# A change to a kernel

A Trainium2 kernel in raw Bass. Each change is traced through the code before it is run; then its result is given, and at the end why.

## The inputs

From the reference program:

~~~python
D_MODEL = 2048
BATCH = 1
SEQ = 256
DEPTH = 2
CHUNK = 64
EPS = 1e-6
D_MIX = D_MODEL
D_LRU = D_MIX // 2
LRU_BLOCKS = 16
LRU_BLOCK = D_LRU // LRU_BLOCKS
CONV_WIDTH = 4
LRU_C = 8.0
HEAD_DIM = 64
N_Q_HEADS = (D_MIX - D_LRU) // HEAD_DIM
N_KV_HEADS = 2
Q_PER_KV = N_Q_HEADS // N_KV_HEADS
Q_DIM = N_Q_HEADS * HEAD_DIM
KV_DIM = N_KV_HEADS * HEAD_DIM
IN_COLS = 2 * D_LRU + Q_DIM + 2 * KV_DIM
WINDOW = 128
WINDOW_CHUNKS = WINDOW // CHUNK
S5_GROUP = 16
S5_GROUPS = D_MODEL // S5_GROUP
S5_STATE = 64
D_FF = 4 * D_MODEL
N_EVEN = (DEPTH + 1) // 2
N_ODD = DEPTH // 2
NEG_INF = -1e30
kernel_name = "hybrid_rglru_swa_sink_s5_trunk"
~~~

The reference program's inputs, by name, type and shape:

~~~text
x: float32 [1, 256, 2048]
mix_norm_e: float32 [1, 2048]
w_in_e: float32 [1, 2048, 3328]
conv_w: float32 [1, 4, 1024]
conv_b: float32 [1, 1024]
lru_wa: float32 [1, 16, 64, 64]
lru_ba: float32 [1, 1024]
lru_wx: float32 [1, 16, 64, 64]
lru_bx: float32 [1, 1024]
lru_lambda: float32 [1, 1024]
q_gain: float32 [1, 64]
k_gain: float32 [1, 64]
sinks: float32 [1, 16]
w_out_e: float32 [1, 2048, 2048]
mix_norm_o: float32 [1, 2048]
s5_lam_re: float32 [1, 128, 64]
s5_lam_im: float32 [1, 128, 64]
s5_log_step: float32 [1, 128]
s5_b_re: float32 [1, 128, 64, 16]
s5_b_im: float32 [1, 128, 64, 16]
s5_c_re: float32 [1, 128, 16, 64]
s5_c_im: float32 [1, 128, 16, 64]
s5_d: float32 [1, 2048]
w_glu: float32 [1, 2048, 4096]
ffn_norm: float32 [2, 2048]
w_up: float32 [2, 2048, 8192]
w_down: float32 [2, 8192, 2048]
~~~

## The kernel

This version passes the check below. Parts that the changes do not touch are left out, as marked.

~~~python
from contextlib import ExitStack, contextmanager
import math
import concourse.bass as bass
from concourse import mybir
F32 = mybir.dt.float32
F32R = mybir.dt.float32r
ACT = mybir.ActivationFunctionType
ALU = mybir.AluOpType
AX = mybir.AxisListType
P = 128
D = 2048
L = 256
KC = D // P
# ... lines 14 to 18 left out
HD = 64
# ... lines 20 to 29 left out
TPC = 4
SH = 16
CT = 4
NC4 = L // CT
NSLOT = 5
S_IN, S_OUT, S_DIR, S_COS, S_SIN, S_ALL = 0, 512, 1024, 1280, 1536, 2048
# ... lines 36 to 58 left out
    def __init__(self, sem, value=0):
        self.sem, self.start, self.count, self.seen = sem, value, 0, 0
# ... lines 61 to 69 left out
    def wait(self, eng, n=1):
# ... lines 71 to 86 left out
def trunk_kernel(nc, x, mix_norm_e, w_in_e, conv_w, conv_b, lru_wa, lru_ba, lru_wx, lru_bx, lru_lambda,
# ... lines 88 to 90 left out
    ctx = ExitStack()
    with ctx:
        def sb(name, shape, dt=F32, on=ctx):
            return on.enter_context(nc.sbuf_tensor(name, shape, dt))
        def sem(name):
            return ctx.enter_context(nc.semaphore(name))
# ... lines 97 to 99 left out
        xT = sb("xT", [P, KC, L])
        with ExitStack() as o:
            slot = sb("slot", [P, NSLOT - 1, S_ALL], on=o)
        A1 = sb("A1", [P, KC, 2 * L], F32R)
        with ExitStack() as o:
            xc = sb("xc", [P, LC, L], on=o)
            lr = sb("lr", [P, LC, L], on=o)
            s5w = sb("s5w", [P, 20, NT], on=o)
            prow = sb("prow", [N_PCOL, P], on=o)
            prow2 = sb("prow2", [N_PCOL2, P], on=o)
            lrow = sb("lrow", [P, P], on=o)
            srow = sb("srow", [1, 2 * NT + 2 * LC], on=o)
        A2 = sb("A2", [P, KC, 2 * L], F32R)
        raw = sb("raw", [P, NU, UK, TW])
        Wh = sb("Wh", [P, NU, UK, TW], F32R)
        Wl = sb("Wl", [P, NU, UK, TW], F32R)
        with ExitStack() as o:
            xin = sb("xin", [P, 2, D], on=o)
        with ExitStack() as o:
            bc = sb("bc", [P, 2, 2, KC * HD], on=o)
            lamp = sb("lamp", [P, 2, NT, CT], on=o)
# ... lines 121 to 127 stand in the diff
        with ExitStack() as o:
            us = sb("us", [P, KC, TPC, NC4], on=o)
            us2 = sb("us2", [P, 4, TPC, NC4], on=o)
            ab = sb("ab", [P, 2, 2, TPC, 2, NC4], on=o)
            zb = sb("zb", [P, 2, TPC, 2, NC4], on=o)
            pp = sb("pp", [P, 2, 2, TPC, 2, NC4 + 1], on=o)
            yb = sb("yb", [P, 2, TPC, NC4], on=o)
            yt = sb("yt", [P, 3, L], on=o)
            uc = sb("uc", [P, 2, 2, CT, NC4], on=o)
            rss = sb("rss", [P, NC4], on=o)
        with ExitStack() as o:
            lt = sb("lt", [P, LC, L], on=o)
        qT = sb("qT", [P, LC, L])
        kvT = sb("kvT", [P, 2, L])
        with ExitStack() as o:
            li = sb("li", [P, LC, L], on=o)
        xb = sb("xb", [P, LC, L + 3])
        gT = sb("gT", [P, LC, L])
        wax = sb("wax", [P, 2, LC, P])
        with ExitStack() as o:
            la = sb("la", [P, LC, L], on=o)
        pb = sb("pb", [P, 2, NCH, P])
        pt = sb("pt", [P, 2, NCH, P])
        kd = sb("kd", [P, NKV, L])
        vw = sb("vw", [P, 3, P])
        rsel = sb("rsel", [NH, NH, HD])
        cross = sb("cross", [P, 2, 2, L])
        sq = sb("sq", [P, 2, L])
        ss = sb("ss", [P, 2, L])
        rs = sb("rs", [P, L])
# ... lines 158 to 163 stand in the diff
        hsel = sb("hsel", [P, 34])
        pcol = sb("pcol", [P, N_PCOL])
        pcol2 = sb("pcol2", [P, N_PCOL2])
        lcol = sb("lcol", [P, 2, NT])
        scol = sb("scol", [P, NT + LC])
        rot1 = sb("rot1", [P, 2, NT])
        rot4 = sb("rot4", [P, 2, NT])
        rho = sb("rho", [P, NT])
        rho4 = sb("rho4", [P, NT])
        lam = sb("lam", [P, 2, NT])
        coef = sb("coef", [P, 2, NT])
        dcol = sb("dcol", [P, NT])
        idm = sb("idm", [P, SH])
        jm = sb("jm", [P, CT])
        ls = sb("ls", [P, 6, LC])
        am = sb("am", [P, 2, 6, NCH])
        ps = ctx.enter_context(nc.psum_tensor("ps", [P, 4, 512], F32))
        px = ctx.enter_context(nc.psum_tensor("px", [P, 4, 512], F32))
        x_loaded = [sem(f"x_loaded{i}") for i in range(4)]
        gain_loaded = sem("gain_loaded")
        x_copied = sem("x_copied")
# ... lines 185 to 220 left out
        dve_seq = sem("dve_seq")
# ... lines 222 to 234 left out
        lru_h = sem("lru_h")
        lru_y = sem("lru_y")
        qk_sq = sem("qk_sq")
        qk_sum = sem("qk_sum")
        qk_var = sem("qk_var")
        qk_root = sem("qk_root")
        qk_norm = sem("qk_norm")
        qk_wide = sem("qk_wide")
        q_normed = sem("q_normed")
        kd_ready = sem("kd_ready")
        v_t = sem("v_t")
        v_ready = sem("v_ready")
        scored = sem("scored")
        maxed = sem("maxed")
        expd = sem("expd")
        probs = sem("probs")
        p_t = sem("p_t")
        p_copied = sem("p_copied")
        att_o = sem("att_o")
        d_zero = sem("d_zero")
        d_loaded = sem("d_loaded")
# ... lines 256 to 262 stand in the diff
        kx_ready = sem("kx_ready")
        wout_ready = sem("wout_ready")
        uc_ready = sem("uc_ready")
        pp_zero = sem("pp_zero")
        rss_ready = sem("rss_ready")
        us_ready = sem("us_ready")
        s5_v = sem("s5_v")
        s5_rot = sem("s5_rot")
        s5_z = sem("s5_z")
        s5_rho = sem("s5_rho")
        s5_g = sem("s5_g")
        s5_p = sem("s5_p")
        s5_y = sem("s5_y")
        s5_ge = sem("s5_ge")
        s5_hi = sem("s5_hi")
        zeroed = sem("zeroed")
        out_t = sem("out_t")
        out_c = sem("out_c")
        block = ctx.enter_context(nc.Block())
        braw = bc[:, 0].rearrange("p k (j h) -> p k j h", h=SH)
        craw = bc[:, 1].rearrange("p k (c n) -> p k c n", c=KC)
        kshift = bc.rearrange("p w k (c n) -> p (w k) c n", c=KC)
        kdir = stg.rearrange("p b (c n) -> p (b c) n", n=TPC * HD)
        identg = ident.rearrange("p (t g h) -> p g t h", t=TPC, g=2)
# ... lines 287 to 297 stand in the diff
            return px[:, 2, 0:L].rearrange("p (t n) -> p t n", t=TPC)
        def rho_bank():
            return px[:, 1, :].rearrange("p (t k n) -> p t k n", t=TPC, k=2)
        def g_bank():
            return px[:, 3, :].rearrange("p (t k n) -> p t k n", t=TPC, k=2)
        def glu_unit(u):
            s, h = divmod(u, 2)
            return s, (P_GLU + h) % 2
        def slot_of(c):
            return slot[:, c % NSLOT, :] if c % NSLOT < NSLOT - 1 else slot_last[:, :]
        def cos_of(c):
            return slot_of(c)[:, S_COS:S_SIN].rearrange("p (t n) -> p t n", t=TPC).unsqueeze(2)\
                .to_broadcast([P, TPC, 2, NC4])
        def sin_of(c):
            return slot_of(c)[:, S_SIN:S_ALL].rearrange("p (t k n) -> p t k n", t=TPC, k=2)
        root18 = pb[0:NH, 0].rearrange("p n q -> p (n q)")[:, 0:L]
        def squares_of(j, c):
            return pt[:, j % 2].rearrange("p n q -> p (n q)")[:, c * L:c * L + L]
        def wide_root(half):
            return px[:, half // 2, (half % 2) * L:(half % 2) * L + L]
        def out_before(j):
            return {6: range(5), 7: range(5, 6), 8: range(6, 8)}[j]
        def sum_bank(n):
            return px[:, 0 if n == 3 else 3, 0:L]
        def prepared_at(c):
            return 4 + 41 * c // 15
# ... lines 324 to 336 left out
        def _(sp):
# ... lines 338 to 370 left out
            for k, w in enumerate((lru_wa, lru_wx)):
                for h in range(2):
                    half = slice(64 * h, 64 * h + 64)
# ... lines 374 to 407 left out
            for c in range(KC):
                sp.wait_ge(s5_ge, c + 1)
                sp.dma_start(y_d[c].rearrange("(t q) (j n) -> (q j) t n", t=TPC, j=CT), yb[:, c % 2])\
# ... lines 411 to 433 left out
        def _(pe):
            mm = nc.tensor.matmul
            pe.wait_ge(consts, 1)
            pe.wait_ge(gain_loaded, 16)
            nc.tensor.transpose(px[:, 3, 0:KC], prow[0:KC, :], ident[0:KC, 0:KC]).then_inc(gain_t, 1)
            def channels_major(i):
# ... lines 440 to 443 left out
                for c in range(2):
                    for a in range(2):
                        last = nc.tensor.transpose(px[:, i % 3, c * L + a * P:c * L + a * P + P],
                                                   xin[:, a, bass.ts(2 * i + c, P)], ident[:, :])
                last.then_inc(xt_done, 1)
            def first_unit(u):
# ... lines 450 to 452 left out
                for t in range(2):
                    for c in range(UK):
                        k = s * UK + c
                        cols = slice(t * P, t * P + P)
                        wide = lambda: mm(ps[:, 2 * h + t, :], Wh[:, u % NU, c, cols], A1[:, k, :],
                                          start=(k == 0), stop=(k == KC - 1))
                        half = lambda: mm(ps[:, 2 * h + t, 0:L], Wl[:, u % NU, c, cols], A1[:, k, 0:L],
# ... lines 460 to 467 left out
            def pair(g, d, A, ready=None, base=0, per_unit=0, turn=0, beside=None):
# ... lines 469 to 471 left out
                for s in range(NU):
# ... lines 473 to 475 left out
                    for t in range(2):
                        for c in range(UK):
                            n = s * UK + c
                            k = (n + turn * UK) % KC
                            cols = slice(t * P, t * P + P)
                            wide = lambda: mm(ps[:, b + t, :], Wh[:, s, c, cols], A[:, k, :],
                                              start=(n == 0), stop=(n == KC - 1))
                            half = lambda: mm(ps[:, b + t, 0:L], Wl[:, s, c, cols], A[:, k, 0:L],
# ... lines 484 to 493 left out
            def channel_sum(n):
                pe.wait_ge(squared, 8 * n)
                mm(sum_bank(n), ones[:, :], ss[:, 0], start=True, stop=False)
                mm(sum_bank(n), ones[:, :], ss[:, 1], start=False, stop=True).then_inc(rms_sum, 1)
# ... lines 498 to 501 left out
            def parameters():
                pe.wait_ge(gain_ready, 1)
                pe.wait_ge(par_loaded, 16 * N_PAR)
                row = px[:, 3]
                nc.tensor.transpose(row[:, 0:N_PCOL], prow[:, :], ident[0:N_PCOL, 0:N_PCOL])
                nc.tensor.transpose(row[:, 120:120 + N_PCOL2], prow2[:, :], ident[0:N_PCOL2, 0:N_PCOL2])
                nc.tensor.transpose(row[:, 146:146 + P], lrow[:, :], ident[:, :])
                steps = srow[0:1, 0:2 * NT].rearrange("a (j g) -> a g j", g=2)
                snk = srow[0:1, 2 * NT:].rearrange("a (j g) -> a g j", g=2)
                for g in range(2):
                    mm(row[64 * g:64 * g + 64, 274:274 + NT], ones[0:1, 0:64], steps[:, g], start=True, stop=True)
                    last = mm(row[64 * g:64 * g + 64, 274 + NT:274 + NT + LC], ones[0:1, 0:64], snk[:, g],
# ... lines 514 to 531 left out
            for a in range(2):
                last = mm(sum_bank(1)[:, bass.ts(a, P)], ones[:, :], sq[:, a, 0:P], start=True, stop=True)
            last.then_inc(rms_sum, 1)
            def head_sums(j):
                pe.wait_ge(qk_sq, j + 1)
                for c in range(2 if j < 4 else 1):
                    i = 2 * j + c
                    last = mm(px[0:NH, 3, L:2 * L], hsel[:, 16 - 2 * i:16 - 2 * i + NH], squares_of(j, c),
# ... lines 540 to 547 left out
            def values():
                for w in range(3):
                    last = nc.tensor.transpose(px[:, 2, w * P:w * P + P], kvT[:, 1, w * CH:w * CH + P], ident[:, :])
                last.then_inc(v_t, 1)
            def widen(i, half):
                return mm(px[:, half // 2, (half % 2) * L:(half % 2) * L + L],
                          rsel[:, 2 * i:2 * i + 2, :].rearrange("p h n -> p (h n)"), root18[:, :],
                          start=True, stop=True)
            def scores(i):
# ... lines 557 to 561 left out
                for n in range(NCH):
                    for h in range(2):
                        half = slice(64 * h, 64 * h + 64)
                        k0 = max(n - 1, 0) * CH
                        nk = P if n else CH
                        last = mm(px[half, i % 2, n * P:n * P + nk], qT[half, i, n * CH:n * CH + CH],
                                  kd[half, i // 4, k0:k0 + nk], start=True, stop=True)
                last.then_inc(scored, 1)
            def transpose_probs(i):
# ... lines 571 to 573 left out
                for n in range(NCH):
                    nk = P if n else CH
                    last = nc.tensor.transpose(px[0:nk, 2, n * P:n * P + P], pb[:, i % 2, n, 0:nk], ident[:, :])
                last.then_inc(p_t, 1)
            def weigh_values(i):
# ... lines 579 to 581 left out
                for n in range(NCH):
                    for h in range(2):
                        nk = P if n else CH
                        last = mm(px[64 * h:64 * h + 64, 3, n * CH:n * CH + CH],
# ... lines 586 to 588 left out
            def gates(c):
# ... lines 590 to 595 left out
                for k in range(2):
                    last = mm(px[:, c % 2, k * L:k * L + L], wax[:, k, c, :], xc[:, c, :], start=True, stop=True)
# ... lines 598 to 611 left out
                    pe.wait_ge(kd_ready, 1)
                    widen(LC - 1, 7).then_inc(qk_wide, 1)
                i, odd = divmod(n - ATT0, 2)
                if not odd and 0 <= i < LC:
                    scores(i)
                if not odd and 0 <= i - 2 < LC:
                    transpose_probs(i - 2)
                if odd and 0 <= i - 2 < LC:
                    weigh_values(i - 2)
                if 0 <= n - GATE0 < LC:
                    gates(n - GATE0)
            for g in range(P_XB, P_OUT):
                pair(g, g % 2, A1, beside=lambda s: beside((g - P_XB) * NU + s))
            pair(P_OUT, P_OUT % 2, A2, turn=2, ready=a2_ready, base=0, per_unit=4)
            double_pairs(pe, 7, lambda j, d: pair(j + (P_OUT + 1), (P_OUT + 1 + d) % 2, A2, turn=2), last=1)
            def s5_c_columns(c):
                if c == 0:
                    pe.wait_ge(bc_loaded, 64)
                if c >= 1:
                    pe.wait_ge(ct_ready, c)
                for k in range(2):
# ... lines 633 to 668 stand in the diff
                    if quarter0 and isinstance(j, int) and j == 0:
                        channel_sum(norm)
                def down(j, d, q=0):
                    pair(q * 16 + j + (g0 + 8), (g0 + d) % 2, A2, a2_ready, q * 8 + a2_at, 2)
                if hook:
                    for q in range(QTR - 1):
                        for j in range(8):
                            up(j, j % 2, q, q == 0)
                            hook(q * 16 + j)
                        for j in range(8):
                            down(j, j % 2, q)
                            hook(q * 16 + 8 + j)
                else:
                    double_pairs(pe, 8, up, first=2)
                    double_pairs(pe, 8, down)
                    with pe.Fori(1, QTR - 1) as q:
                        double_pairs(pe, 8, lambda j, d: up(j, d, q, False))
                        double_pairs(pe, 8, lambda j, d: down(j, d, q))
                double_pairs(pe, 8, lambda j, d: up(j, d, QTR - 1, False))
                def last_down(j, d):
                    if last_hook and isinstance(j, int):
# ... lines 690 to 693 left out
            def s5_in(c):
# ... lines 695 to 698 left out
                for t in range(TPC):
                    for k in range(2):
                        for g in range(2):
                            own = slice(64 * g, 64 * g + 64)
                            n = S_IN + (2 * t + k) * HD
                            last = mm(v_bank()[own, t, k, :], slot_of(c)[own, n:n + HD], us2[own, c % 4, t, :],
                                      start=True, stop=True)
                last.then_inc(s5_v, 1)
            def s5_out(c):
# ... lines 708 to 711 left out
                for t in range(TPC):
                    for g in range(2):
                        own = slice(64 * g, 64 * g + 64)
                        mm(y_bank()[own, t, :], direct[own, t], us2[own, c % 4, t, :], start=True, stop=False)
                    for k, w, m in ((0, 0, 0), (0, 1, 1), (1, 1, 0), (1, 0, 1)):
                        for g in range(2):
                            own = slice(64 * g, 64 * g + 64)
                            n = S_OUT + (2 * t + k) * HD
                            last = mm(y_bank()[own, t, :], slot_of(c)[own, n:n + HD], pp[own, c % 2, w, t, m, 0:NC4],
# ... lines 721 to 724 left out
            def glu_piece(n):
# ... lines 726 to 732 left out
                for c in range(UK):
                    k = s * UK + c
                    cols = slice(t * P, t * P + P)
                    wide = lambda: mm(ps[:, 2 * d + t, :], Wh[:, u % NU, c, cols], A2[:, k, :],
                                      start=(k == 0), stop=(k == KC - 1))
                    half = lambda: mm(ps[:, 2 * d + t, 0:L], Wl[:, u % NU, c, cols], A2[:, k, 0:L],
# ... lines 739 to 760 left out
            def frames_major(i):
# ... lines 762 to 764 left out
                for a in range(2):
                    for c in range(2):
                        last = nc.tensor.transpose(px[:, i % 2, (2 * a + c) * P:(2 * a + c + 1) * P],
                                                   xT[:, 2 * i + c, a * P:a * P + P], ident[:, :])
# ... lines 769 to 775 left out
        def _(act):
            fn = nc.scalar.activation
# ... lines 778 to 784 left out
            act.preload_act_table(ACT.Copy)
            def split(g, s):
# ... lines 787 to 789 left out
                fn(Wh[:, s], raw[:, s], ACT.Copy).then_inc(hi_split, 1)
            def cross_terms(d):
                fn(cross[:, d], ps[:, 2 * d:2 * d + 2, L:2 * L], ACT.Copy).then_inc(crossed, 1)
# ... lines 793 to 802 left out
            def rms():
                act.preload_act_table(ACT.Sqrt)
                var.wait(act)
                root.inc(fn(rs[:, :], nv[:, :], ACT.Sqrt))
            def operand_from_x(j, col):
                xf.wait(act)
                for c in range(2):
                    last = fn(A1[:, bass.ds(j * 2 + c, 1), 0:L], xT[:, bass.ds(j * 2 + c, 1), :], ACT.Copy,
                              scale=gain(j * 2 + (col + c)))
                hi.inc(last)
            act.wait_ge(gain_ready, 1)
            for i in range(KC // 2):
                act.wait_ge(xt_done, i + 1)
                src = px[:, i % 3, :].rearrange("p (c t) -> p c t", c=2)
                fn(xT[:, 2 * i:2 * i + 2, :], src, ACT.Copy).then_inc(x_copied, 1)
                for c in range(2):
                    last = fn(A1[:, 2 * i + c, 0:L], src[:, c], ACT.Copy, scale=gain(G_MIX0 + 2 * i + c))
# ... lines 820 to 823 left out
            for a in range(2):
                if a:
                    act.wait_ge(x_squares, a)
                fn(la.rearrange("p c t -> p (c t)"), xin[:, a, :], ACT.Square, accum_out=xsq[:, a:a + 1]).then_inc(x_squares, 1)
# ... lines 828 to 837 left out
            fn(s5w[:, 0, :], scol[:, 0:NT], ACT.Exp).then_inc(s5_exp, 1)
            pair(2, 0)
            act.wait_ge(s5_arg, 2)
            fn(s5w[:, 7, :], s5w[:, 1, :], ACT.Exp)
            fn(s5w[:, 8, :], s5w[:, 6, :], ACT.Tanh, scale=0.5)
            fn(ls[:, 1, :], ls[:, 0, :], ACT.Exp, scale=-1.0)
            fn(s5w[:, 4, :], s5w[:, 4, :], ACT.Sin)
            fn(s5w[:, 5, :], s5w[:, 5, :], ACT.Sin).then_inc(s5_exp, 1)
            pair(3, 1)
            pair(4, 0)
            def softmax_exp(i):
# ... lines 849 to 852 left out
                for n in range(NCH):
                    nk = P if n else CH
                    fn(pb[:, d, n, 0:nk], px[:, d, n * P:n * P + nk], ACT.Exp, bias=am[:, d, 1, n:n + 1],
                       scale=HD ** -0.5, accum_out=am[:, d, 2, n:n + 1])
                fn(am[:, d, 3, :], am[:, d, 1, :], ACT.Exp, bias=scol[:, NT + i:NT + i + 1]).then_inc(expd, 1)
            def copy_probs(i):
                d = i % 2
                act.wait_ge(p_t, i + 1)
                fn(pt[0:64, d, 0, :], px[0:64, 2, 0:P], ACT.Copy)
                fn(pt[:, d, 1:NCH, :], px[:, 2, P:NCH * P].rearrange("p (n q) -> p n q", n=NCH - 1), ACT.Copy)\
                    .then_inc(p_copied, 1)
            def attended(i):
# ... lines 865 to 867 left out
                hi.inc(fn(A2[:, LC + i, 0:L], px[:, 3, 0:L], ACT.Copy))
            def gates(c):
                act.wait_ge(gates_mm, c + 1)
                fn(lr[:, c], px[:, c % 2, 0:L], ACT.Sigmoid, bias=pcol2[:, C_BA + c:C_BA + c + 1])
                fn(li[:, c], px[:, c % 2, L:2 * L], ACT.Sigmoid, bias=pcol2[:, C_BX + c:C_BX + c + 1])\
                    .then_inc(gates_sg, 1)
            def beside(n):
                if n == SLOT_ROOT:
                    act.wait_ge(qk_var, 1)
                    fn(root18[:, :], nv[0:NH, :], ACT.Sqrt).then_inc(qk_root, 1)
# ... lines 878 to 890 left out
                if n == GATE0 + LC:
                    act.wait_ge(gates_sg, LC)
                    act.wait_ge(lru_sp, 1)
                    for c in range(LC):
                        fn(lt[:, c], lr[:, c], ACT.Tanh, scale=ls[:, 4, c:c + 1])
                if n == GATE0 + LC + 1:
                    for c in range(LC):
                        fn(lr[:, c], lr[:, c], ACT.Exp, scale=ls[:, 5, c:c + 1]).then_inc(lru_a, 1)
            for g in range(P_XB, P_OUT):
                pair(g, g % 2, beside=lambda s: beside((g - P_XB) * NU + s))
            for c in range(0, LC, 4):
                act.wait_ge(lru_m2, c // 4 + 1)
                fn(lt[:, c:c + 4], lt[:, c:c + 4], ACT.Sqrt).then_inc(lru_m, 1)
            act.wait_ge(g_ready, 4)
            for c in range(0, LC, 4):
                fn(gT[:, c:c + 4], gT[:, c:c + 4], ACT.Gelu_apprx_tanh).then_inc(lru_h, 1)
            for c in range(LC):
                act.wait_ge(lru_y, c + 1)
                hi.inc(fn(A2[:, c, 0:L], gT[:, c], ACT.Copy))
# ... lines 910 to 913 left out
            def store_frames(j):
                for i in out_before(j):
                    act.wait_ge(out_t, i + 1)
                    fn(xin.rearrange("p a (i d) -> p a i d", i=8)[:, :, i, :],
                       px[:, i % 2, :].rearrange("p (a d) -> p a d", a=2), ACT.Copy).then_inc(out_c, 1)
            def mlp(g0, final, hook=None, last_hook=None):
                def up(j, d, q=0, quarter0=True, beside=None):
# ... lines 921 to 924 left out
                    hi.inc(fn(A2[:, bass.ds(j * 2, 2), 0:L], cross[:, c], ACT.Copy))
# ... lines 926 to 933 left out
                else:
                    double_pairs(act, 8, up, (hi, 2), (hid, 2), first=2)
                    double_pairs(act, 8, down)
                    with trips(act, QTR - 2, (hi, 8), (hid, 8)) as q:
                        double_pairs(act, 8, lambda j, d: up(j, d, q + 1, False), (hi, 2), (hid, 2))
                        double_pairs(act, 8, lambda j, d: down(j, d, q + 1))
                double_pairs(act, 8, lambda j, d: up(j, d, QTR - 1, False), (hi, 2), (hid, 2))
                xf.skip(8 * (QTR - 1))
                if not final:
                    for j in range(8):
                        down(j, j % 2, QTR - 1, beside=lambda s: last_hook(j, s))
                    last_hook(8, 2)
                else:
                    def last_down(j, d):
                        if isinstance(j, int):
                            store_frames(j)
                        down(j, d, QTR - 1, nxt=not (isinstance(j, int) and j == 7))
                    double_pairs(act, 8, last_down, last=2)
                    store_frames(8)
            def s5_c_columns(c):
                act.wait_ge(ct_mm, c + 1)
# ... lines 955 to 972 stand in the diff
                    i, b = j - 1, (j - 1) % 2
                    xf.wait(act)
                    if i == 0:
                        act.wait_ge(kd_stored, 16)
                    if i >= 2:
                        act.wait_ge(u_stored[b], 16 * (i // 2))
                    for k in range(2):
                        last = fn(uc[:, b, k], xT[:, 2 * i + k, :].rearrange("p (n j) -> p j n", j=CT), ACT.Copy,
                                  scale=gain(G_MIX1 + 2 * i + k))
                    last.then_inc(uc_ready, 1)
                    act.wait_ge(uc_ready, i + 1)
                    act.dma_start(u_d[2 * i:2 * i + 2].rearrange("c p f -> p c f"),
                                  uc[:, b].rearrange("p c j n -> p c (j n)")).then_inc(u_stored[b], 16)
            mlp(P_MLP0, False, prepare, scaled_input)
            def s5_decay(c):
                if c == 0:
                    fn(rho_bank()[:, :, :, 0], ones[:, 0:2 * TPC].rearrange("p (t k) -> p t k", t=TPC), ACT.Copy, scale=0.0)
                else:
                    act.wait_ge(s5_g, c)
                fn(rho_bank()[:, :, :, 1:NC4],
                   rho4[:, steps_of(c)].unsqueeze(2).unsqueeze(3).to_broadcast([P, TPC, 2, NC4 - 1]), ACT.Copy)\
                    .then_inc(s5_rho, 1)
            def s5_gelu(c):
# ... lines 996 to 998 left out
                fn(yb[:, c % 2], y_bank(), ACT.Gelu_apprx_tanh).then_inc(s5_ge, 1)
            def s5_high(c):
                act.wait_ge(y_loaded[c % 3], 16 * (c // 3 + 1))
                fn(A2[:, c, 0:L], yt[:, c % 3, :], ACT.Copy).then_inc(s5_hi, 1)
# ... lines 1003 to 1018 left out
            def glu_gate(j, c):
                act.wait_ge(pair_read, j + (P_GLU + 1))
                gate.inc(fn(cross[:, c], cross[:, c], ACT.Sigmoid))
                xf.wait(act)
                for k in range(2):
                    last = fn(A1[:, bass.ds(j + (k - 1), 1), 0:L], xT[:, bass.ds(j + (k - 1), 1), :], ACT.Copy,
                              scale=gain(j + (G_FF1 + k - 1)))
# ... lines 1026 to 1045 left out
        def _(dve):
# ... lines 1047 to 1052 left out
            def link(ins):
                seq.inc(ins)
                seq.again(dve)
# ... lines 1056 to 1058 left out
            def parameters():
                dve.wait_ge(par_t, 1)
                row = px[:, 3]
# ... lines 1062 to 1066 left out
                nc.vector.tensor_reduce(jm[:, :], ident.rearrange("p (a j) -> p j a", j=CT), AX.X, ALU.add)
                link(nc.vector.tensor_reduce(idm[:, :], ident.rearrange("p (g h j) -> p j h g", g=2, j=CT)[:, CT - 1], AX.X,
# ... lines 1069 to 1072 left out
            nc.vector.tensor_copy(pcol[:, 0:KC], px[:, 3, 0:KC]).then_inc(gain_ready, 1)
            dve.wait_ge(gain_ready, 1)
            for i in range(KC // 2):
                hi.wait(dve)
                dve.wait_ge(x_copied, i + 1)
                src = px[:, i % 3, :].rearrange("p (c t) -> p c t", c=2)
# ... lines 1079 to 1100 left out
            rs2 = rs[:, :].unsqueeze(1).to_broadcast([P, 2, L])
# ... lines 1102 to 1226 left out
            for half in range(2):
                ts(sq[:, half, 0:P], ident[:, :], xsq[:, half:half + 1], None, ALU.mult).then_inc(squared, 4)
# ... lines 1229 to 1236 left out
            link(tt(qT[:, 0:4], qT[:, 0:4], rs[:, :].unsqueeze(1).to_broadcast([P, 4, L]), ALU.mult))
# ... lines 1238 to 1245 left out
            def softmax_max(i):
                d = i % 2
                dve.wait_ge(scored, i + 1)
                s = px[:, d, :].rearrange("p (n k) -> p n k", n=NCH)
                nc.vector.reduce_max(am[:, d, 0, 0:1], s[:, 0, 0:CH], AX.X)
                link(nc.vector.reduce_max(am[:, d, 0, 1:NCH], s[:, 1:NCH], AX.X))
                link(ts(am[:, d, 0, :], am[:, d, 0, :], HD ** -0.5, scol[:, NT + i:NT + i + 1], ALU.mult, ALU.max))
                ts(am[:, d, 1, :], am[:, d, 0, :], -1.0, None, ALU.mult).then_inc(maxed, 1)
            def softmax_norm(i):
# ... lines 1255 to 1258 left out
                tt(pb[:, d, 0, 0:CH], pb[:, d, 0, 0:CH], am[:, d, 4, 0:1].to_broadcast([P, CH]), ALU.mult)
                tt(pb[:, d, 1:NCH], pb[:, d, 1:NCH], am[:, d, 4, 1:NCH].unsqueeze(2).to_broadcast([P, NCH - 1, P]),
                   ALU.mult).then_inc(probs, 1)
            def attended(i):
                hi.wait(dve)
                tt(A2[:, LC + i, L:2 * L], px[:, 3, 0:L], A2[:, LC + i, 0:L].bitcast(F32), ALU.subtract)\
# ... lines 1265 to 1267 left out
            def beside(n):
# ... lines 1269 to 1272 left out
                if n == SLOT_SUM:
                    dve.wait_ge(qk_sum, 5)
                    ts(nv[0:NH, :], px[0:NH, 3, L:2 * L], 1.0 / HD, EPS, ALU.mult, ALU.add).then_inc(qk_var, 1)
                    dve.wait_ge(v_t, 1)
                    nc.vector.tensor_copy(vw[:, :, :], px[:, 2, 0:3 * P].rearrange("p (w n) -> p w n", w=3))\
# ... lines 1278 to 1309 left out
                if n == GATE0 + LC + 1:
                    for c in range(0, LC, 4):
                        h = slice(c, c + 4)
# ... lines 1313 to 1320 left out
            for c in range(0, LC, 4):
                h = slice(c, c + 4)
# ... lines 1323 to 1339 left out
            def mlp(g0, final, hook=None):
# ... lines 1341 to 1346 left out
                    hi.wait(dve)
                    k = bass.ds(j * 2, 2)
                    tt(A2[:, k, L:2 * L], cross[:, c], A2[:, k, 0:L].bitcast(F32), ALU.subtract).then_inc(a2_ready, 1)
                def down(j, d, q=0, nxt=True, beside=None):
                    c = (g0 + d) % 2
                    pair(q * 16 + j + (g0 + 8), c, nxt=nxt, beside=beside)
                    residual(j, c)
                if hook:
                    for q in range(QTR - 1):
                        for j in range(8):
                            up(j, j % 2, q, q == 0, beside=lambda s: hook(q * 16 + j, s))
                        for j in range(8):
                            down(j, j % 2, q, beside=lambda s: hook(q * 16 + 8 + j, s))
                else:
                    double_pairs(dve, 8, up, (hi, 2), (seq, 2), first=2)
                    double_pairs(dve, 8, down)
                    with trips(dve, QTR - 2, (hi, 8), (seq, 8)) as q:
                        double_pairs(dve, 8, lambda j, d: up(j, d, q + 1, False), (hi, 2), (seq, 2))
                        double_pairs(dve, 8, lambda j, d: down(j, d, q + 1))
                double_pairs(dve, 8, lambda j, d: up(j, d, QTR - 1, False), (hi, 2), (seq, 2))
                double_pairs(dve, 8, lambda j, d: down(j, d, QTR - 1,
                                                       nxt=not (final and isinstance(j, int) and j == 7)), last=2)
            def prepare(n, s):
                for c in range(KC):
# ... lines 1371 to 1377 stand in the diff
                frames = rs.rearrange("p (n j) -> p j n", j=CT)[:, j]
                if j == 0:
                    link(ts(rss[:, :], frames, jm[:, 0:1], None, ALU.mult))
                else:
                    last = stt(rss[:, :], frames, jm[:, j:j + 1], rss[:, :], ALU.mult, ALU.add)
                    if j < CT - 1:
                        link(last)
            last.then_inc(rss_ready, 1)
            def s5_rotate(c):
                dve.wait_ge(s5_v, c + 1)
                if c >= 2:
                    dve.wait_ge(s5_z, c - 1)
                tt(ab[:, c % 2, 0], v_bank(), cos_of(c), ALU.mult)
                tt(ab[:, c % 2, 1], v_bank(), sin_of(c), ALU.mult).then_inc(s5_rot, 1)
            def s5_scan(c):
                dve.wait_ge(s5_z, c + 1)
                dve.wait_ge(s5_rho, c + 1)
                if c >= 1:
                    dve.wait_ge(s5_p, c)
                nc.vector.tensor_tensor_scan(px[:, 3, :], px[:, 1, :], zb[:, c % 2].rearrange("p t k n -> p (t k n)"),
                                             0.0, ALU.mult, ALU.add).then_inc(s5_g, 1)
# ... lines 1399 to 1412 left out
            def glu_gate(j, c):
                gate.wait(dve)
                link(tt(cross[:, c], cross[:, c], cross[:, 1 - c], ALU.mult))
                xs = xT[:, bass.ds(j - 1, 2), :].rearrange("p c (n i) -> p c i n", i=CT)
                tt(xs, xs, cross[:, c].rearrange("p c (i n) -> p c i n", i=CT), ALU.add).then_inc(x_final, 1)
# ... lines 1418 to 1435 left out
        def _(pool):
# ... lines 1437 to 1439 left out
            def link(ins):
                seq.inc(ins)
                seq.again(pool)
            link(nc.gpsimd.memset(ident[:, :], 0.0))
# ... lines 1444 to 1447 left out
            nc.gpsimd.affine_select(out=ident[:, :], in_=ident[:, :], compare_op=ALU.not_equal, fill=1.0, base=0,
# ... lines 1449 to 1464 left out
            for col, src in ((C_QG, q_gain), (C_KG, k_gain)):
                for h in range(2):
                    pool.dma_start(prow2[col:col + 1, h * HD:h * HD + HD], src).then_inc(par_loaded, 16)
# ... lines 1468 to 1472 left out
            nc.gpsimd.tensor_copy(rsel[:, :, :], ident[0:NH, 0:NH].unsqueeze(2).to_broadcast([NH, NH, HD]))\
# ... lines 1474 to 1485 left out
            for j in range(4):
                c = slice(2 * j, 2 * j + 2)
                pool.wait_ge(xb_ready, j + 1)
                def column(k):
                    return pcol[:, k + 2 * j:k + 2 * j + 2].unsqueeze(2).to_broadcast([P, 2, L])
# ... lines 1491 to 1504 left out
            for k, s5_b in enumerate((s5_b_re, s5_b_im)):
                pool.dma_start(braw[:, k], s5_b[0].rearrange("(j g) p h -> (g p) j h", g=2)).then_inc(bc_loaded, 16)
            for k, s5_c in enumerate((s5_c_re, s5_c_im)):
# ... lines 1508 to 1510 left out
            pool.dma_start(dcol[CT - 1::CT, :], s5_d[0].rearrange("(t q) -> q t", q=2 * SH), allow_slow_non_contiguous=True)\
                .then_inc(d_loaded, 16)
            nc.gpsimd.memset(stg[:, :, S_DIR:S_COS], 0.0).then_inc(d_zero, 1)
            norm_squares(2, 0)
            def product(out_re, out_im, a, b):
                shape = lambda n: t4[:, n, 0:TPC].rearrange("p t h j -> p (t h j)")[:, 0:NT]
                link(tt(shape(0), a[0], b[0], ALU.mult))
                link(tt(shape(1), a[1], b[1], ALU.mult))
                link(tt(shape(2), a[0], b[1], ALU.mult))
                link(tt(shape(3), a[1], b[0], ALU.mult))
                link(tt(out_re, shape(0), shape(1), ALU.subtract))
                link(tt(out_im, shape(2), shape(3), ALU.add))
            def power(i):
                return [lamp[:, k, :, i - 1] for k in range(2)]
            def weight(j):
                return [ep[:, k, :, j] for k in range(2)]
            pool.wait_ge(s5_small, 1)
            for k in range(2):
                link(nc.gpsimd.tensor_copy(power(1)[k], lam[:, k, :]))
                link(nc.gpsimd.tensor_copy(weight(CT - 1)[k], coef[:, k, :]))
            product(*power(2), power(1), power(1))
            product(*power(3), power(2), power(1))
            product(*power(4), power(2), power(2))
            for i in range(1, CT):
                product(*weight(CT - 1 - i), weight(CT - 1), power(i))
            pool.wait_ge(bc_loaded, 64)
# ... lines 1537 to 1543 stand in the diff
                link(tt(t4[:, 0], braws[0], weights[0], ALU.mult))
                link(tt(t4[:, 1], braws[1], weights[1], ALU.mult))
                link(tt(t4[:, 2], braws[0], weights[1], ALU.mult))
                link(tt(t4[:, 3], braws[1], weights[0], ALU.mult))
                tt(bp[:, c % 2, 0], t4[:, 0], t4[:, 1], ALU.subtract)
                tt(bp[:, c % 2, 1], t4[:, 2], t4[:, 3], ALU.add).then_inc(bp_ready, 1)
                if c >= 2:
                    pool.wait_ge(kx_ready, c - 1)
                tt(kd1[:, c % 2], idm[:, :].unsqueeze(1).to_broadcast([P, TPC, SH]),
                   dcol[:, steps_of(c)].unsqueeze(2).to_broadcast([P, TPC, SH]), ALU.mult).then_inc(kd1_ready, 1)
            def turns(c):
                if c >= 2:
                    pool.wait_ge(stg_stored[c % 2], 16 * (c // 2))
                cos = stg[:, c % 2, S_COS:S_SIN].rearrange("p (t n) -> p t n", t=TPC)
                sin = stg[:, c % 2, S_SIN:S_ALL].rearrange("p (t k n) -> p t k n", t=TPC, k=2)
                half = t4.rearrange("p w t h j -> p w (t h j)")
                tmp = [half[:, w, 0:TPC * NC4 // 2].rearrange("p (t n) -> p t n", t=TPC) for w in range(4)]
                tt_copy = nc.gpsimd.tensor_copy
                tt_copy(cos[:, :, 0], rot4[:, 0, steps_of(c)])
                link(tt_copy(sin[:, :, 0, 0], rot4[:, 1, steps_of(c)]))
                n = 1
                while n < NC4:
                    c0, s0 = cos[:, :, 0:n], sin[:, :, 0, 0:n]
                    ct_, st_ = [v[:, :, n - 1:n].to_broadcast([P, TPC, n]) for v in (cos, sin[:, :, 0])]
                    link(tt(tmp[0][:, :, 0:n], c0, ct_, ALU.mult))
                    link(tt(tmp[1][:, :, 0:n], s0, st_, ALU.mult))
                    link(tt(tmp[2][:, :, 0:n], s0, ct_, ALU.mult))
                    link(tt(tmp[3][:, :, 0:n], c0, st_, ALU.mult))
                    tt(cos[:, :, n:2 * n], tmp[0][:, :, 0:n], tmp[1][:, :, 0:n], ALU.subtract)
                    link(tt(sin[:, :, 0, n:2 * n], tmp[2][:, :, 0:n], tmp[3][:, :, 0:n], ALU.add))
                    n *= 2
                link(nc.gpsimd.tensor_scalar(sin[:, :, 1], sin[:, :, 0], -1.0, None, ALU.mult))
# ... lines 1576 to 1582 stand in the diff
                link(tt(t4[:, 1], cs[1], ls_[1], ALU.mult))
                link(tt(t4[:, 2], cs[1], ls_[0], ALU.mult))
                link(tt(t4[:, 3], cs[0], ls_[1], ALU.mult))
                tt(to[:, :, 0], t4[:, 0], t4[:, 1], ALU.add)
                tt(to[:, :, 1], t4[:, 2], t4[:, 3], ALU.subtract).then_inc(wout_ready, 1)
            def store(c):
# ... lines 1589 to 1601 stand in the diff
            pool.wait_ge(kx_ready, KC)
            for i in range(CT):
                for j in range(i + 1):
                    pool.dma_start(kshift[j::CT, i], kx[CT - 1 - i + j::CT]).then_inc(kd_shifted, 16)
            for b in range(2):
                pool.wait_ge(stg_stored[b], 16 * (KC // 2))
            pool.wait_ge(kd_shifted, 16 * 10)
            for i in range(CT):
                last = nc.gpsimd.tensor_copy(kdir.rearrange("p c (n i) -> p i c n", i=CT)[:, i], kshift[:, i])
            link(last)
            pool.dma_start(par_d[:, :, S_DIR:S_COS].rearrange("c p n -> p c n"), kdir).then_inc(kd_stored, 16)
            pool.wait_ge(kd_stored, 16)
            nc.gpsimd.memset(pp[:, :, :, :, :, 0:1], 0.0).then_inc(pp_zero, 1)
            def input_rows(i):
                b = i % 2
                pool.wait_ge(u_stored[b], 16 * (i // 2 + 1))
                if i >= 2:
                    pool.wait_ge(u_loaded[b], 16 * (i // 2))
                pool.dma_start(us[:, 2 * i:2 * i + 2].rearrange("p c t n -> p (c t) n"),
                               u_d[2 * i:2 * i + 2].rearrange("c (t q) (j n) -> (q j) (c t) n", t=TPC, j=CT))\
                    .then_inc(u_loaded[b], 16)
            pool.wait_ge(rms_sum, 2)
# ... lines 1624 to 1631 left out
            def s5_input(c):
# ... lines 1633 to 1636 left out
                tt(us2[:, c % 4], us[:, c], rss[:, :].unsqueeze(1).to_broadcast([P, TPC, NC4]), ALU.mult).then_inc(us_ready, 1)
# ... lines 1638 to 1661 left out
def kernel(**inputs):
# ... lines 1663 to 1672 left out
    for i, (shape, dtype) in enumerate(_OUTS):
# ... lines 1674 to 1679 left out
~~~

## The check

Each version is built for the chip and then run in the instruction-level simulator with its race detector on. The run must end, and the outputs must be finite and agree with the reference within bounds. A version can fail by a data race, a semaphore race, a deadlock, NaN or inf, wrong values, a read of memory that it has not written, or a refusal by the build. The simulator fills memory that was never written with NaN and refuses most reads of bytes that still belong to an earlier tile.

## Change 1, to the kernel above

~~~diff
--- before.py
+++ after.py
@@ -121,7 +121,6 @@
             ep = sb("ep", [P, 2, NT, CT], on=o)
             t4 = sb("t4", [P, 4, TPC, SH, CT], on=o)
             bp = sb("bp", [P, 2, 2, TPC, SH, CT], on=o)
-            ct = sb("ct", [P, 2, 2, TPC, SH], on=o)
             stg = sb("stg", [P, 2, S_ALL], on=o)
             kx = sb("kx", [P, KC, TPC * SH], on=o)
             kd1 = sb("kd1", [P, 2, TPC, SH], on=o)
@@ -158,6 +157,8 @@
         nv = sb("nv", [P, L])
         nw = sb("nw", [P, L])
         xsq = sb("xsq", [P, 2])
+        with ExitStack() as o:
+            cti = sb("cti", [P, 2, TPC, HD + 2 * SH], on=o)
         slot_last = sb("slot_last", [P, S_ALL])
         ident = sb("ident", [P, P])
         ones = sb("ones", [P, P])
@@ -256,7 +257,7 @@
         ct_mm = sem("ct_mm")
         ct_ready = sem("ct_ready")
         bp_ready = sem("bp_ready")
-        win_mm = sem("win_mm")
+        cti_ident = sem("cti_ident")
         win_ready = sem("win_ready")
         kd1_ready = sem("kd1_ready")
         k_mm = sem("k_mm")
@@ -287,11 +288,11 @@
         def steps_of(c):
             return slice(TPC * c, TPC * c + TPC)
         def win_bank():
-            return px[:, 0, :]
+            return px[:, 0:2, 0:4 * (HD + SH)].rearrange("p b (t n) -> p b t n", t=2)
         def ct_bank():
             return px[:, 2, 0:2 * HD].rearrange("p (k n) -> p k n", k=2)
-        def k_bank():
-            return px[:, 1, 0:HD].rearrange("p (t h) -> p t h", t=TPC)
+        def ct_of(c, k):
+            return cti[:, c % 2, :, k * (HD + SH):k * (HD + SH) + SH]
         def v_bank():
             return px[:, 0, :].rearrange("p (t k n) -> p t k n", t=TPC, k=2)
         def y_bank():
@@ -633,36 +634,29 @@
                     for g in range(2):
                         last = mm(ct_bank()[64 * g:64 * g + 64, k, :], craw[:, k, c, :], identg[:, g], start=True, stop=True)
                 last.then_inc(ct_mm, 1)
-            def s5_b_rows(c):
+            def s5_rows_and_kernels(c):
                 pe.wait_ge(bp_ready, c + 1)
+                pe.wait_ge(ct_ready, c + 1)
+                if c == 0:
+                    pe.wait_ge(cti_ident, 2)
                 if c >= 1:
                     pe.wait_ge(win_ready, c)
-                for t in range(TPC):
-                    for k in range(2):
-                        for g in range(2):
-                            own = slice(64 * g, 64 * g + 64)
-                            n = (2 * t + k) * HD
-                            last = mm(win_bank()[own, n:n + HD], bp[own, c % 2, k, t].rearrange("p h j -> p (h j)"),
-                                      ident[own, own], start=True, stop=True)
-                last.then_inc(win_mm, 1)
-            def s5_kernels(c):
-                pe.wait_ge(ct_ready, c + 1)
-                if c >= 1:
                     pe.wait_ge(kx_ready, c)
                 for t in range(TPC):
                     for k in range(2):
                         for g in range(2):
                             own = slice(64 * g, 64 * g + 64)
-                            last = mm(k_bank()[own, t, :], bp[own, c % 2, k, t].rearrange("p h j -> p (h j)"),
-                                      ct[own, c % 2, k, t, :], start=(k == 0), stop=(k == 1))
+                            n = k * (HD + SH)
+                            last = mm(win_bank()[own, t // 2, t % 2, n:n + HD + SH],
+                                      bp[own, c % 2, k, t].rearrange("p h j -> p (h j)"),
+                                      cti[own, c % 2, t, k * SH:k * SH + HD + SH], start=True, stop=True)
                 last.then_inc(k_mm, 1)
             def prepare(n):
                 for c in range(KC):
                     if n == prepared_at(c):
                         s5_c_columns(c)
-                        s5_b_rows(c)
                     if n == prepared_at(c) + 1:
-                        s5_kernels(c)
+                        s5_rows_and_kernels(c)
             def mlp(g0, a1_at, a1_unit, a2_at, norm, last_hook=None, hook=None):
                 def up(j, d, q=0, quarter0=True):
                     pair(q * 16 + j + g0, (g0 + d) % 2, A1, a1_ready, a1_at, a1_unit)
@@ -955,18 +949,20 @@
                 if c >= 2:
                     act.wait_ge(wout_ready, c - 1)
                     act.wait_ge(k_mm, c - 1)
-                fn(ct[:, c % 2, 0].rearrange("p t h -> p (t h)"), ct_bank()[:, 0], ACT.Copy)
-                fn(ct[:, c % 2, 1].rearrange("p t h -> p (t h)"), ct_bank()[:, 1], ACT.Copy, scale=-1.0)\
-                    .then_inc(ct_ready, 1)
+                for k, sign in enumerate((1.0, -1.0)):
+                    last = fn(ct_of(c, k), ct_bank()[:, k].rearrange("p (t h) -> p t h", t=TPC), ACT.Copy, scale=sign)
+                last.then_inc(ct_ready, 1)
             def s5_b_rows(c):
-                act.wait_ge(win_mm, c + 1)
+                act.wait_ge(k_mm, c + 1)
                 if c >= 2:
                     act.wait_ge(stg_stored[c % 2], 16 * (c // 2))
-                fn(stg[:, c % 2, S_IN:S_OUT], win_bank(), ACT.Copy).then_inc(win_ready, 1)
+                fn(stg[:, c % 2, S_IN:S_OUT].rearrange("p (b t n) -> p b t n", b=2, t=2),
+                   win_bank()[:, :, :, SH:SH + 2 * HD], ACT.Copy).then_inc(win_ready, 1)
             def prepare(n, s):
                 for c in range(KC):
                     if n == prepared_at(c) + 1 and s == 1:
                         s5_c_columns(c)
+                    if n == prepared_at(c) + 2 and s == 1:
                         s5_b_rows(c)
             def scaled_input(j, s):
                 if j >= 1 and s == 2:
@@ -1371,7 +1367,10 @@
                     if n == prepared_at(c) + 2 and s == 1:
                         dve.wait_ge(k_mm, c + 1)
                         dve.wait_ge(kd1_ready, c + 1)
-                        tt(kx[:, c].rearrange("p (t h) -> p t h", t=TPC), k_bank(), kd1[:, c % 2], ALU.add).then_inc(kx_ready, 1)
+                        to = kx[:, c].rearrange("p (b t h) -> p b t h", b=2, t=2)
+                        diagonal = kd1[:, c % 2].rearrange("p (b t) h -> p b t h", b=2)
+                        link(tt(to, win_bank()[:, :, :, 0:SH], diagonal, ALU.add))
+                        tt(to, win_bank()[:, :, :, SH + 2 * HD:2 * SH + 2 * HD], to, ALU.add).then_inc(kx_ready, 1)
             mlp(P_MLP0, False, prepare)
             rms()
             for j in range(CT):
@@ -1537,7 +1536,6 @@
             pool.wait_ge(d_loaded, 16)
             def b_powers(c):
                 if c >= 2:
-                    pool.wait_ge(win_mm, c - 1)
                     pool.wait_ge(k_mm, c - 1)
                 braws = [braw[:, k, steps_of(c)].unsqueeze(3).to_broadcast([P, TPC, SH, CT]) for k in range(2)]
                 weights = [ep[:, k, steps_of(c)].unsqueeze(2).to_broadcast([P, TPC, SH, CT]) for k in range(2)]
@@ -1576,7 +1574,7 @@
             def c_powers(c):
                 pool.wait_ge(ct_ready, c + 1)
                 pool.wait_ge(bp_ready, min(c + 2, KC))
-                cs = [ct[:, c % 2, k].unsqueeze(3).to_broadcast([P, TPC, SH, CT]) for k in range(2)]
+                cs = [ct_of(c, k).unsqueeze(3).to_broadcast([P, TPC, SH, CT]) for k in range(2)]
                 ls_ = [lamp[:, k, steps_of(c)].unsqueeze(2).to_broadcast([P, TPC, SH, CT]) for k in range(2)]
                 to = stg[:, c % 2, S_OUT:S_DIR].rearrange("p (t k h i) -> p t k h i", t=TPC, k=2, i=CT)
                 link(tt(t4[:, 0], cs[0], ls_[0], ALU.mult))
@@ -1589,13 +1587,20 @@
                 pool.wait_ge(win_ready, c + 1)
                 pool.wait_ge(wout_ready, c + 1)
                 pool.dma_start(par_d[c], stg[:, c % 2, :]).then_inc(stg_stored[c % 2], 16)
+            for g in range(2):
+                own = slice(64 * g, 64 * g + 64)
+                nc.gpsimd.tensor_copy(cti[own, :, :, SH:SH + HD].rearrange("p b t n -> p (b t) n"),
+                                      ident[own, own].unsqueeze(1).to_broadcast([64, 2 * TPC, HD])).then_inc(cti_ident, 1)
+            pool.wait_ge(cti_ident, 2)
             b_powers(0)
             for c in range(KC):
                 turns(c)
+                if c >= 1:
+                    store(c - 1)
                 if c + 1 < KC:
                     b_powers(c + 1)
                 c_powers(c)
-                store(c)
+            store(KC - 1)
             pool.wait_ge(ct_mm, KC)
             nc.gpsimd.memset(kshift, 0.0).then_inc(d_zero, 1)
             pool.wait_ge(d_zero, 3)
~~~

### Trace

1. The hunks in order.
 - SBUF: `ct` leaves the early overlay, so `stg`, `kx` and `kd1` move down 1024 bytes. `cti` [P,2,4,96] is scoped just before `slot_last`.
 - Semaphores: `win_mm` goes and `cti_ident` comes.
 - PSUM: `win_bank` becomes px banks 0 and 1, 320 columns each, and `k_bank` goes. `ct_of` is a view of `cti`.
 - PE: `s5_b_rows` and `s5_kernels` merge into `s5_rows_and_kernels` at `prepared_at(c) + 1`.
 - ACT: writes `ct_of`, and reads the B rows one pair later, on `k_mm`.
 - DVE: `kx` becomes two adds.
 - Pool: `b_powers` drops a wait, `c_powers` reads `ct_of`, an identity fill is added, and `store` moves one trip later.

2. Shapes. A `cti` row holds C_re at 0:16, identity at 16:80 and negated C_im at 80:96. `ct_of(c, k)` starts at 80k, which gives 0 and 80. The moving operand `k * SH:k * SH + HD + SH` is 0:80 for k=0 and 16:96 for k=1. Output starts at 80k within 160 columns per step, giving K_re 0:16, B_re 16:80, B_im 80:144 and K_im 144:160. ACT reads `SH:SH + 2 * HD` = 16:144, and DVE reads 0:16 and 144:160. For t=3 the output is bank 1, t index 1, columns 160:320, inside 512. The `stg` view (b t n)=(2,2,128) gives (2t+k)*64, the former layout.

3. Do the separate starts lose a sum? Every matmul has `start=True, stop=True` on its own columns. The Trainium skill says a first matmul clears written bits over the bank and quadrants, not data. No later matmul accumulates there, so nothing is lost. DVE forms diagonal + K_re, `link` waits for it, and then K_im is added. Each add has one PSUM input, which the VectorE limit allows.

4. Is each byte of `cti` written before PE reads it? Identity columns come from two Pool copies, ident[0:64,0:64] and ident[64:128,64:128] broadcast to [64,8,64], each adding 1 to `cti_ident`. PE waits for 2 at c=0. The C columns follow `pe.wait_ge(ct_ready, c + 1)`. Overwriting buffer c%2 on trip c waits for `wout_ready` c-1 and `k_mm` c-1, covering both readers of trip c-2.

5. Does `cti` collide with `slot_last`? It takes 2*4*96*4 = 3072 bytes, inside the 8192 of `slot_last` if the scope reuses that address. The load into `slot_last` is left out. Its source `par_d` receives its S_DIR columns only in the DMA that increments `kd_stored`. That DMA follows `kx_ready` 16 and both full `stg_stored` waits, so PE and `c_powers` have finished with `cti` by then. A whole-row load after it is ordered, though the load's own wait is not visible.

6. Does the 1024-byte shift meet a new owner? Relative to `bc`, `stg` now runs 28672 to 45056 and `kx` to 49152. The early memset of S_DIR moves from 33792 to 32768 and, for the second buffer, from 41984 to 40960. With `qT` at the same base, those remain in `wax` and `pt`, which held them before. `uc` lies near 46208 to 50304 and is first written after `kd_stored`. No new early owner appears for the bytes of that memset.

7. Waits lost with the removed block. `bp[c % 2]` was guarded by `win_mm` and `k_mm`; the merged block is the only reader now, so `k_mm` c-1 suffices. PE overwriting banks 0 and 1 waits for `win_ready` c and `kx_ready` c, covering ACT and DVE.

8. Does moving `store` free `t4` too soon? `turns(c+1)` now follows `c_powers(c)` with no `wout_ready` wait, and its `tmp` lies in `t4`, which the last two adds read. Before the first `tmp` write stands `link(tt_copy(sin[:, :, 0, 0], ...))`, a wait on the completion of an instruction queued behind those adds. Each Q7 core runs its share in order and the partitions are the same, so that wait closes the hazard.

9. Deadlock. Trip c=0: turns, `b_powers(1)`, `c_powers(0)` on `ct_ready` 1, given by ACT at n=5. Trip 1: `store(0)` needs `win_ready` 1, from ACT at n=6 after PE's `k_mm` following pair 5. Middle, c=8: prepared_at is 25. PE after pair 26 needs `bp_ready` 9, made in Pool trip 7 after `store(6)`, which needs `win_ready` 7, from ACT at prepared_at(6)+2 = 22. ACT's `stg_stored[0]` 64 at n=27 needs `store(6)`, issued then. Last: prepared_at(15)=45, PE after 46, ACT and DVE at 47, the last hook number of three quarters of 16. `store(KC - 1)` after the loop completes eight stores per buffer. The waits form no cycle.

10. Do ACT and DVE share a bank unordered? ACT does `act.wait_ge(k_mm, c + 1)` and reads banks 0 and 1 at 16:144. DVE waits for the same count and `kd1_ready`, then reads the same banks at other columns, both at `prepared_at(c) + 2`, s 1. Before, ACT read bank 0 and DVE bank 1. The skill states that reads by two engines in one bank and quadrant collide on the chip, so this is a real hazard if nothing else orders them. The printed semaphores do not. The hooks sit inside `pair`, where ACT's `hi_split` for a unit may feed DVE's split around the same hook. Those lines are left out. The two reads share no written byte, so an ordinary race over bytes finds none; whether the check counts read against read in a bank is not shown.

11. Neighbours. DVE's added `link` occurs in the hook path, which Python unrolls, so no loop trip count changes. Bank 3 serves the channel sum unless norm is 3, and bank 2 serves `ct_bank`; neither meets the enlarged `win_bank`.

12. Weighing. Layout, counts, reuse and sums close. The riskiest new access is the paired PSUM read of step 10: overwriting is closed by `pe.wait_ge(kx_ready, c)` with `win_ready`, while read against read stays open. A pass is forecast narrowly, with a bank conflict the main alternative.

Verdict before the run: it passes the check (chance of passing: 57 in 100).

### Result

The version failed with a data race.

~~~text
PsumBankConflict: PSUM bank conflict (core 0): DVE READ(px) and the earlier Activation READ(px) both use PSUM bank 4, partitions 0-31, and nothing orders them: the earlier instruction is Activation instruction #312 and engine DVE is only synchronized with Activation instructions through #311.
Prior Instruction I-10058 : ACT Activation wait:S[k_mm]>=1 out=[dt.float32@stg_set:[[4096, 128], [1, 512]]] in=[dt.float32@px_set+16:[[2048, 128], [512, 2], [160, 2], [1, 128]], 0, 1, 0] func=ActivationFunctionType.Copy  update:S[win_ready]++1
Current Instruction I-12838 : DVE TensorTensor wait:S[kd1_ready]>=1 out=[dt.float32@kx_set:[[1024, 128], [1, 64]]] in=[dt.float32@px_set:[[2048, 128], [512, 2], [160, 2], [1, 16]], dt.float32@kd1_set:[[128, 128], [1, 64]]] op=AluOpType.add  update:S[dve_seq]++1
~~~

## Trying a fix

Step 10 found it: ACT's read that increments `win_ready` and DVE's `kx` add share PSUM bank 4, which is `px` bank 0, and DVE trails at ACT #311 of #312. A DVE wait on `win_ready` orders both adds, in both banks.

~~~diff
--- before.py
+++ after.py
@@ -1368,4 +1368,5 @@
                         dve.wait_ge(k_mm, c + 1)
                         dve.wait_ge(kd1_ready, c + 1)
+                        dve.wait_ge(win_ready, c + 1)
                         to = kx[:, c].rearrange("p (b t h) -> p b t h", b=2, t=2)
                         diagonal = kd1[:, c % 2].rearrange("p (b t) h -> p b t h", b=2)
~~~

Both adds now start after ACT's read has completed, and `pe.wait_ge(kx_ready, c)` still keeps PE's next write behind them. ACT's wait on `stg_stored` needs `store(c - 2)`, whose chain asks only for earlier `kx_ready` counts, so no printed cycle appears. The remaining risks are the left-out order of ACT's hook inside `pair` and a hidden fault around `cti` and the load of `slot_last`; both look small. Chance of passing: 85 in 100.

The patched version passed the check.

The run confirms that the added wait on `win_ready` orders the reads without deadlock; the patched version was not run on a chip. It cures the fault and keeps the change whole. It gives up the freedom of DVE's two adds to run beside ACT's copy. The older `dve.wait_ge(k_mm, c + 1)` is now implied, since that copy itself waits for the count. The reverse order, ACT waiting on `kx_ready`, was not tried.

## Why change 1 failed

The deciding rule is in the Trainium skill's PSUM page: two engines may not use one bank and quadrant at once, two reads included, whichever columns they take. Before the change, `win_bank` was px bank 0 and `k_bank` px bank 1, so the two readers needed no order between them. By that page a chip raises `PSUM_COLLISION` when such reads overlap, and they mostly return wrong data.

The trace in hindsight. Step 10 found the exact pair, then left it open: "whether the check counts read against read in a bank is not shown". The text of the check indeed names neither read pairs nor PSUM banks, but the PSUM page counts an ACT read against a DVE read as a collision, disjoint columns included. With equal waits on `k_mm` printed on both sides, that was enough to forecast a failure. Possible ordering through the unseen splits was speculation and should not have carried weight.

Step 12 then preferred a pass while calling read against read open, though step 10 itself had said that the printed semaphores do not order the two.

Step 5 is wrong that `par_d` receives its S_DIR columns only in the DMA that increments `kd_stored`. `pool.dma_start(par_d[c], stg[:, c % 2, :])` writes whole rows, with the zeros of `stg` in those columns, and the later DMA writes their final values. Step 6's offsets rest on sizes not fully printed. The case turns on neither step. The patched version passed with the rest of the change as it was.

To carry over. When a change packs results for two reading engines into one bank and quadrant of PSUM, require that waits, direct or through a chain, order the two reads themselves; a shared wait on the producing matmul does not, and disjoint columns do not help.
